# A change to a kernel

A Trainium2 kernel in raw Bass. Each change is traced through the code before it is run; then its result is given, and at the end why.

## The inputs

From the reference program:

~~~python
D_MODEL = 1024
BATCH = 1
SEQ = 512
DEPTH = 1
CHUNK = 64
Q_BLOCK = 128
MLA_HEADS = 8
MLA_NOPE = 64
MLA_ROPE = 32
MLA_QK = MLA_NOPE + MLA_ROPE
MLA_V = 64
Q_LORA = 256
KV_LORA = 128
ROPE_BASE = 10000.0
CA_HEADS = 8
CA_HEAD_DIM = 64
LEFT_CHUNKS = 8
BAND = (LEFT_CHUNKS + 1) * CHUNK
MAX_REL = 256
MLA_WIDTH = MLA_HEADS * MLA_V
CA_WIDTH = CA_HEADS * CA_HEAD_DIM
IN_WIDTHS = (Q_LORA, KV_LORA, MLA_ROPE, CA_WIDTH, CA_WIDTH, CA_WIDTH, D_MODEL, D_MODEL)
IN_WIDTH = Q_LORA + KV_LORA + MLA_ROPE + 3 * CA_WIDTH + 2 * D_MODEL
N_GROUPS = 4
EXPERTS_PER_GROUP = 8
N_EXPERTS = N_GROUPS * EXPERTS_PER_GROUP
TOP_K = 2
EXPERT_FF = 256
NORM_EPS = 1e-6
NEG_INF = -1e30
N_MOD = 6
D_MIX = 2 * D_MODEL
D_ATT = D_MIX // 2
ATT_HEAD_DIM = 64
ATT_HEADS = D_ATT // ATT_HEAD_DIM
ATT_STEPS = 128
DILATIONS = (1, 4, 16)
D_SSM = D_MIX - D_ATT
SSM_HEAD_DIM = 64
SSM_HEADS = D_SSM // SSM_HEAD_DIM
SSM_GROUPS = 2
SSM_STATE = 128
CONV_WIDTH = 4
CHUNK_2 = 128
NORM_EPS_2 = 1e-5
def setup_inputs(seed=0):
    out = dict(first_inputs(seed))
    for name, value in second_inputs(seed + 1).items():
        if name != "x":
            out[name + "_2"] = value
    return out
def setup_inputs(seed=0):
    import zlib
    import numpy as np
    out = dict(_drawn_inputs(seed))
    spreads = {}
    factors = {'g_mix': 3.245,
     'g_q': 8.0,
     'g_kv': 3.425,
     'b_re': 11.138,
     'conv_b_2': 3.549,
     'ln_b_2': 2.675,
     'b_rg': 5.2,
     'g_ffn': 2.872}
    for name, (base, spread) in spreads.items():
        noise = np.random.default_rng([zlib.crc32(name.encode()), seed]).standard_normal(out[name].shape)
        drawn = base * np.exp(spread * noise) if base else spread * noise
        out[name] = __import__('jax').numpy.asarray(drawn.astype(out[name].dtype))
    for name, factor in factors.items():
        out[name] = (out[name] * factor).astype(out[name].dtype)
    return out
~~~

## The kernel

This version passes the check below. Parts that the changes do not touch are left out, as marked.

~~~python
from contextlib import ExitStack
import numpy as np
import concourse.bass as bass
from concourse import mybir
F32 = mybir.dt.float32
F32R = mybir.dt.float32r
I32 = mybir.dt.int32
ALU = mybir.AluOpType
ACT = mybir.ActivationFunctionType
AX_X = mybir.AxisListType.X
P = 128
T = 512
TT = T // P
D = 1024
KT = D // P
# ... lines 16 to 20 left out
N_EXP, SLOTS = 32, 64
# ... lines 22 to 46 left out
def build(nc, xT_d, vec_d, rows_d, pos_d, rel_d, wr_d, wdt_d, pre_d, moe_d, post_d, out_d):
    ctx = ExitStack()
    with ctx:
        def sb(name, shape, dt=F32):
            return ctx.enter_context(nc.sbuf_tensor(name, shape, dt))
        def sem(name):
            return ctx.enter_context(nc.semaphore(name))
# ... lines 54 to 58 left out
        RA = sb("RA", [P, KT, T])
        RB, RBr = region("RB", [P, KT, T])
        RC, RCr = region("RC", [P, KT, T])
        RD, RDr = region("RD", [P, KT, T])
        RE, REr = region("RE", [P, KT, T])
        RF, RFr = region("RF", [P, KT, T])
        RG, RGr = region("RG", [P, KT, T])
        RH, RHr = region("RH", [P, KT, T])
        SB = sb("SB", [P, 2, T])
# ... lines 68 to 71 left out
        RINV = sb("RINV", [P, T])
        MASK = sb("MASK", [P, T])
        ident = sb("ident", [P, P])
        ones = sb("ones", [P, P])
# ... lines 76 to 79 left out
        small = sb("small", [P, 256])
# ... lines 81 to 86 left out
        ps = [ctx.enter_context(nc.psum_tensor(f"ps{i}", [P, T], F32)) for i in range(8)]
        ext_d = nc.dram_tensor("ext_scratch", [HG, 640], F32, kind="Internal").ap()
        exp_d = nc.dram_tensor("expert_rows", [N_EXP * SLOTS + MAX_OVER * P, D], F32, kind="Internal").ap()
        mod = small[:, 8:56]
        A1 = small[:, 56:64]
        A2 = small[:, 64:72]
        gt1h = small[:, 72:80]
        rowsum = small[:, 80:96]
        rsinv = small[:, 96:112]
# ... lines 96 to 101 stand in the diff
        def ada_rows(c):
            return RF[:, 4 + c % 2, :]
        def nmax(n, s):
            i = 140 + n % 2 * 2 + s
            return small[:, i:i + 1]
# ... lines 107 to 121 left out
        qbT, kbT = RC[:, 0:4, :], RC[:, 4:8, :]
# ... lines 123 to 125 left out
        RCf = RC[:, :, :].rearrange("p a b -> p (a b)")
        REf = RE[:, :, :].rearrange("p a b -> p (a b)")
        RFf = RF[:, :, :].rearrange("p a b -> p (a b)")
        RDf = RD[:, :, :].rearrange("p a b -> p (a b)")
# ... lines 130 to 143 left out
        earlier = OTK[:, 0, 256:256 + (TT - 1) * N_EXP].rearrange("p (t e) -> p t e", t=TT - 1)
# ... lines 145 to 156 left out
        v2 = REf.rearrange("p (t d) -> p t d", t=TT)
# ... lines 158 to 167 left out
        yt_full = sem("yt_full")
# ... lines 169 to 175 left out
        x_hi = sem("x_hi")
        x_lo = sem("x_lo")
# ... lines 178 to 195 left out
        sq_ready = sem("sq_ready")
        sq_used = sem("sq_used")
        rinv_ok = sem("rinv_ok")
        rinv_used = sem("rinv_used")
        h_ok = sem("h_ok")
        acc = sem("acc")
        ev = [sem("ev0"), sem("ev1")]
# ... lines 203 to 218 left out
        x1_ok = sem("x1_ok")
# ... lines 220 to 223 left out
        pos_full = sem("pos_full")
        list_ok = sem("list_ok")
        oh_ready = sem("oh_ready")
        got = sem("got")
        x_ev = sem("x_ev")
# ... lines 229 to 235 stand in the diff
        rope_ok = sem("rope_ok")
        ang_ok = sem("ang_ok")
        pos_in = sem("pos_in")
        zero_ok = sem("zero_ok")
# ... lines 240 to 274 left out
        def V(name, i=0, n=1):
            return vec[:, V_AT[name] + i:V_AT[name] + i + n]
        M_S1, M_G, M_O, M_Q2, M_XBC, M_Z, M_OUT = 0, 16, 40, 48, 72, 84, 100
        def home(m):
            return (m % 4) if m < M_Q2 else (m - M_Q2) % RING
# ... lines 280 to 316 left out
        def slot_base(i):
            return 16 * (M_Q2 // 4) if 4 <= i % MOE_SLOTS < 8 else 0
# ... lines 319 to 346 left out
        PE_H = PE_O + 8
        PE_Q2 = PE_H + 8
        PE_OT2 = PE_Q2 + 24
        PE_XBC = PE_OT2
        PE_XT = PE_XBC + 12
        PE_BT = PE_XT + 8
        PE_YT = PE_BT + 2
        PE_ZA = PE_YT + 8
        PE_ZS = PE_ZA + 8
# ... lines 356 to 362 stand in the diff
        def group_ops(g):
            if g == 0:
                return (lambda h, t: half(qbT, h)[:, t * P:(t + 1) * P], lambda h, w: half(kbT, h)[:, 0:w],
                        lambda h, j: vb[:, j, h * 64:h * 64 + 64], lambda h: bias_hc[:, h, :])
            if g == 1:
                return (lambda h, t: RD[:, h, t * P:(t + 1) * P], lambda h, w: RE[:, h, 0:w],
                        lambda h, j: va[:, j, h * 64:h * 64 + 64], lambda h: MASK[:, :])
            o = (g - 2) * HG
            return (lambda h, t: half(RC, h + o)[:, t * P:(t + 1) * P], lambda h, w: half(RD, h + o)[:, 0:w],
                    lambda h, j: v2[:, j, (h + o) * 64:(h + o) * 64 + 64], lambda h: RG[:, h, :])
# ... lines 373 to 379 left out
        ST_F, ST_AT, ST_SS, ST_VAR = 19, 27, 35, 43
# ... lines 381 to 383 left out
        def _(sp):
# ... lines 385 to 399 left out
            def load_tile(m):
                if m >= 4:
                    sp.wait_ge(*used(m - 4))
                elif m == 0:
# ... lines 404 to 429 left out
            sp.wait_ge(acc, PE_O + KT)
# ... lines 431 to 460 left out
            for n in range(N_POST):
                if n < 4:
                    sp.wait_ge(moe_used, N_FIRST + 8 + n_over * PAIR_TILES)
                elif n < RING:
                    sp.wait_ge(g_in[TT - 1], 32)
                else:
                    sp.wait_ge(*used(M_Q2 + n - RING))
                sp.dma_start(ring[:, n % RING, :], post_d[n]).then_inc(arrival(M_Q2 + n)[0], 16)
            for k in range(KT):
                sp.wait_ge(fin_ok, k + 1)
                sp.dma_start(out_d[k * P:(k + 1) * P, :], RC[:, k, :]).then_inc(out_done, 16)
            sp.wait_ge(out_done, 16 * KT)
        @block.tensor
        def _(pe):
            mm = nc.tensor.matmul
            e_state = [0]
# ... lines 477 to 483 stand in the diff
                k_n = free or KT
                for k in range(k_n):
                    last = mm(bank(e)[:, :], w[:, k * P:(k + 1) * P], x(k), start=(k == 0), stop=(k == k_n - 1))
                last.then_inc(acc, 1)
            def split_tile(out, m, x, first=True, last=True, ready=None, n_k=KT):
                xh, xl = x
                pe.wait_ge(w_split, m + 1)
                for k in range(n_k):
# ... lines 492 to 494 left out
                    mm(out, part(m)[:, w], xh(k), start=first and k == 0, stop=False)
                    mm(out, part(m)[:, w], xl(k), start=False, stop=False)
                    ins = mm(out, remainder(m)[:, w], xh(k), start=False, stop=last and k == n_k - 1)
                return ins
            def split_column(e, m, x, ready=None):
                free_bank(e)
                split_tile(bank(e)[:, :], m, x, ready=ready).then_inc(acc, 1)
            def split_two(e, m, x, ready):
# ... lines 503 to 506 left out
                for k in range(KT):
                    pe.wait_ge(*ready(k))
                    w = slice(k * P, (k + 1) * P)
                    for i in range(2):
                        out = bank(e + i)[:, :]
                        mm(out, part(m + i)[:, w], xh(k), start=(k == 0), stop=False)
                        mm(out, part(m + i)[:, w], xl(k), start=False, stop=False)
                        last = mm(out, remainder(m + i)[:, w], xh(k), start=False, stop=(k == KT - 1))
                        if k == KT - 1:
                            last.then_inc(acc, 1)
            def two(hi, lo):
                return (lambda k: hi[:, k, :]), (lambda k: lo[:, k, :])
            def split_pair_tok(e, m, x):
                xh, xl = x
                pe.wait_ge(w_split, m + 2)
                for t in range(TT):
                    if t % 2 == 0:
                        free_bank(e + t // 2)
                    out = bank(e + t // 2)[:, t % 2 * 256:t % 2 * 256 + 256]
# ... lines 526 to 531 left out
                    if t % 2:
                        last.then_inc(acc, 1)
            def stats(at, n, b, ks=None):
                for k in ks or range(n):
                    pe.wait_ge(sq_ready, at + k + 1)
                    mm(ps[b][:, :], ones[:, :], SQ[:, (at + k) % 2, :], start=(k == 0),
                       stop=(k == n - 1)).then_inc(sq_used, 1)
# ... lines 539 to 645 left out
            for t in range(TT):
                e = PE_U + 12 + t
                free_bank(e)
                mm(bank(e)[:, :], kvnT[:, t * P:(t + 1) * P], ring[:, 6, 512:1024], start=True,
                   stop=True).then_inc(acc, 1)
            split_pair_tok(PE_V[1], M_V + 2, h)
            pe.wait_ge(ev[0], PE_OT // 2)
            pe.wait_ge(ev[1], PE_OT // 2)
            pe.wait_ge(bias_in, 16)
            for h in range(HG):
                if h >= 2:
                    pe.wait_ge(flip_ev, h)
                mm(ps[4 + h % 2][:, :], flip[:, :], bias_hc[:, h, :], start=True, stop=True).then_inc(flip_full, 1)
# ... lines 659 to 665 left out
            for i in range(KT):
# ... lines 667 to 670 left out
                for s in range(2):
                    split_tile(ps[b + s][:, :], m + s, two(RBr, RGr)).then_inc(g_used, 1)
# ... lines 673 to 698 left out
            for i in range(KT):
# ... lines 700 to 711 left out
                last.then_inc(acc, 1)
# ... lines 713 to 719 left out
            pe.wait_ge(ev[0], PE_Q2 // 2)
            pe.wait_ge(ev[1], PE_Q2 // 2)
# ... lines 722 to 800 left out
            down(last_p + 1, dn_at(last_p + 1), n_over)
            pe.wait_ge(z_ev, 2 * EXP_PAIRS + n_over * 2)
            for t in range(TT):
                pe.wait_ge(y_ok, t + 1)
                for k in range(KT):
# ... lines 806 to 816 stand in the diff
            pe.wait_ge(ev[0], PE_OT2 // 2)
            pe.wait_ge(ev[1], PE_OT2 // 2)
            attend((2, 3))
            pe.wait_ge(p_ready, 4 * NU)
            pe.wait_ge(o_ready, 4 * PAIRS)
            for i in range(12):
                split_column(PE_XBC + i, M_XBC + i, two(RCr, RDr), ready=(lambda k: (x_lo, 8 + k + 1)) if i == 0 else None)
            pe.wait_ge(wdt_in, 16)
            for t in range(TT):
                for k in range(KT):
                    last = mm(ps[0][:, t * 16:t * 16 + 16], xT(k)[:, t * P:(t + 1) * P], wdt[:, k, :],
# ... lines 828 to 830 left out
            for i in range(8):
# ... lines 832 to 834 left out
                for c in range(4):
                    last = nc.tensor.transpose(bank(e)[:, c * P:(c + 1) * P],
                                               RG[:, hf * 4 + c, t * P:(t + 1) * P], ident[:, :])
                last.then_inc(acc, 1)
            pe.wait_ge(xbc_ok, 12)
            for g in range(2):
                e = PE_BT + g
                free_bank(e)
                for t in range(TT):
                    last = nc.tensor.transpose(bank(e)[:, t * P:(t + 1) * P], RF[:, g, t * P:(t + 1) * P], ident[:, :])
                last.then_inc(acc, 1)
            pe.wait_ge(adt_ok, 1)
            for c in range(TT):
                mm(ps[1][:, c * 16:c * 16 + 16], upper[:, :], adt_t[:, c, :], start=True, stop=True)
            for c in range(TT):
                last = mm(ps[1][:, 64 + c * 16:80 + c * 16], ones[:, :], adt_t[:, c, :], start=True, stop=True)
            last.then_inc(cs_full, 1)
            pe.wait_ge(ev[0], PE_YT // 2)
            pe.wait_ge(ev[1], PE_YT // 2)
            pe.wait_ge(cs_ok, 1)
            for c in range(TT):
                if c >= 1:
                    pe.wait_ge(y_tok, c)
                for g in range(2):
                    last = mm(ps[0][:, g * P:(g + 1) * P], RF[:, g, c * P:(c + 1) * P], RF[:, 2 + g, c * P:(c + 1) * P],
# ... lines 860 to 888 left out
            for i in range(8):
# ... lines 890 to 896 left out
                last.then_inc(acc, 1)
# ... lines 898 to 905 left out
            def mean(k):
                pe.wait_ge(r_ok, k + 1)
                return mm(ps[4][:, :], ones[:, :], RA[:, k, :], start=(k == 0), stop=(k == KT - 1))
            for i in range(KT):
                e = PE_OUT + i
                free_bank(e)
                for s, x in ((0, two(RDr, REr)), (1, two(RFr, RCr))):
                    last = split_tile(bank(e)[:, :], M_OUT + 2 * i + s, x, first=(s == 0), last=(s == 1),
                                      ready=(lambda k: (x_lo, 24 + KT * s + k + 1)) if i == 0 else None)
                    last.then_inc(*((acc, 1) if s else (half_used, 1)))
# ... lines 916 to 918 left out
            stats(ST_VAR, KT, 5)
# ... lines 920 to 923 left out
        def s1_dst(i):
            b = bank(PE_S1 + i)
# ... lines 926 to 936 left out
        def halves(ap):
            return ap.rearrange("p (a b) -> p a b", a=2)
        def v_dst(e, j):
            return [(vb[:, j % 2 * 2:j % 2 * 2 + 2, j // 2 * 256:j // 2 * 256 + 256], halves(bank(e)[:, :]))], 1.0
        def u_dst(c):
            b = bank(PE_U + c)
            if c < 4:
                return [(RD[0:64, 2 * c, :], b[0:64, :]), (RD[64:128, 2 * c + 1, :], b[64:128, :])], MLA_SCALE
            if c < 8:
                return [((OTK if c % 2 == 0 else PTB)[:, (c - 4) // 2, :], b[:, :])], MLA_SCALE
            if c < 12:
                j = c - 8
                return [(RE[0:64, 2 * j, :], b[0:64, :]), (RE[64:128, 2 * j + 1, :], b[64:128, :])], 1.0
            return [(va[:, c - 12, :], b[:, :])], 1.0
# ... lines 951 to 961 stand in the diff
            links = [0]
            def link(ins):
                links[0] += 1
                ins.then_inc(act_c, 1)
                act.wait_ge(act_c, links[0])
            def evict(e, what):
                pairs, scale = what
                act.wait_ge(acc, e + 1)
                for dst, src in pairs:
                    ins = A(dst, src, ACT.Copy, scale=scale)
                ins.then_inc(ev[e % 2], 1)
            def norm(idx, at, n, b, src, ready, eps):
                for k in range(n):
                    ready(k)
                    if at + k >= 2:
                        act.wait_ge(sq_used, at + k - 1)
                    A(SQ[:, (at + k) % 2, :], src(k), ACT.Square).then_inc(sq_ready, 1)
                root(idx, at, n, b, eps)
            def root(idx, at, n, b, eps):
                act.wait_ge(sq_used, at + n)
                if idx > 0:
                    act.wait_ge(rinv_used, idx)
                link(A(RINV[:, :], ps[b][:, :], ACT.Ln, scale=1.0 / (n * P), bias=eps))
                A(RINV[:, :], RINV[:, :], ACT.Exp, scale=-0.5).then_inc(rinv_ok, 1)
            def hi(m):
                s, count, tile = arrival(m)
                act.wait_ge(s, count)
                if m >= 4:
                    act.wait_ge(*used(m - 4))
                A(part(m), tile, ACT.Copy).then_inc(w_hi, 1)
            def attend(groups):
                first, last_n = groups[0] * NPU, (groups[-1] + 1) * NPU
                def soft(n):
# ... lines 995 to 997 left out
                    for s in range(2):
# ... lines 999 to 1001 left out
                        A(probs(n)[:, s, 0:w], ps[2 * (n % 2) + s][:, 0:w], ACT.Exp, scale=-1.0, bias=nmax(n, s),
                          accum_out=sums(n, s)).then_inc(p_ready, 1)
                def evict_o(pair):
                    act.wait_ge(pv_done, TT * (pair + 1))
                    A(OT_DST[pair // PAIRS][:, pair % PAIRS, :], ps[6][:, :], ACT.Copy).then_inc(o_raw, 1)
                def evict_pt(n):
# ... lines 1008 to 1011 left out
                    A(turned_probs(n)[:, 1, 0:w], ps[5][:, 0:w], ACT.Copy).then_inc(pt_ready[1], 1)
# ... lines 1013 to 1026 left out
            A(cpad[:, :, 0], V("c", 0, 8), ACT.Silu).then_inc(cact_ok, 1)
# ... lines 1028 to 1034 left out
            for k in range(KT):
                act.wait_ge(mod_h, k + 1)
                A(RBr[:, k, :], RD[:, k, :], ACT.Identity, bias=mod[:, k:k + 1]).then_inc(x_hi, 1)
                if k % 2:
                    A(RE[:, k, :], RD[:, k, :], ACT.Identity, bias=mod[:, k:k + 1]).then_inc(h_f, 1)
            for i in range(12):
                hi(i + 2)
                if i == 6:
                    act.wait_ge(ang_ok, 2)
                    A(sinT, sinT, ACT.Sin)
                    A(cosT, cosT, ACT.Sin).then_inc(rope_ok, 1)
                if i % 2:
                    evict(PE_S1 + i, s1_dst(i))
                if i == 7:
                    act.wait_ge(ev[0], 1)
                    norm(1, ST_Q, 2, 2, lambda k: qlT[:, k, :], lambda k: None, eps1)
                if i == 9:
                    act.wait_ge(ev[0], 2)
# ... lines 1053 to 1068 left out
            for k in range(KT):
                act.wait_ge(o_ready, PAIRS + k + 1 if k < PAIRS else 2 * PAIRS)
                A(REr[:, k, :], RH[:, k, :], ACT.Copy).then_inc(oab_hi, 1)
            for i in range(KT):
# ... lines 1073 to 1080 left out
                A(PB[:, i % 2, :], ps[b + 1][:, :], ACT.Tanh, scale=0.5).then_inc(g_tanh, 1)
                hi(M_G + 3 * i + 4)
            def x1_ready(k):
                if k + 2 < KT:
                    hi(M_O + k + 2)
                act.wait_ge(x1_ok, k + 1)
            act.wait_ge(zero_out, 16 * MAX_OVER)
            norm(3, ST_H2, KT, 2, lambda k: RA[:, k, :], x1_ready, eps1)
            for k in range(KT):
                act.wait_ge(mod_h, KT + k + 1)
                A(RB[:, k, :], RB[:, k, :], ACT.Identity, bias=mod[:, 24 + k:25 + k]).then_inc(h_ok, 1)
            for i in range(KT):
                e = PE_H + i
                feat = slice(i % 2 * T, i % 2 * T + T)
                act.wait_ge(acc, e + 1)
                A(h2_hi[:, i // 2, feat], bank(e)[:, :], ACT.Copy)
                A(h2_raw[:, i // 2, feat], bank(e)[:, :], ACT.Copy).then_inc(ev[i % 2], 1)
            act.wait_ge(sp1, 1)
            A(SB[:, 0, 32:52], SB[:, 0, 0:20], ACT.Exp).then_inc(sp2, 1)
            def gate(p, used_at, free_at=0):
# ... lines 1101 to 1103 left out
                A(sg[:, p % 2, :], ps[2 + p % 2][:, 0:256], ACT.Silu).then_inc(sg_done, 1)
            def turned_hidden(p, used_at, q=0):
# ... lines 1106 to 1108 left out
                A(hidT[:, p % 2, :, :], ps[2 + p % 2][:, 0:256].rearrange("p (f s) -> p f s", f=2),
                  ACT.Copy).then_inc(ht_ev, 1)
            def downs(p, used_at, q=0):
# ... lines 1112 to 1114 left out
                A(Z[:, p % 2, 0:T], ps[4][:, :], ACT.Copy).then_inc(z_ev, 1)
                act.wait_ge(moe_used, used_at)
                A(Z[:, p % 2, T:D], ps[5][:, :], ACT.Copy).then_inc(z_ev, 1)
# ... lines 1118 to 1141 left out
            turned_hidden(last_p + 1, N_FIRST, n_over)
            downs(last_p + 1, N_FIRST + 24 + n_over * PAIR_TILES, n_over)
            store(last_p + 1)
            for t in range(TT):
                act.wait_ge(g_in[t], 32)
# ... lines 1147 to 1160 stand in the diff
                A(RCr[:, k, :], RA[:, k, :], ACT.Copy).then_inc(x_hi, 1)
            act.wait_ge(pv_done, 4 * NPU)
            for i in range(13):
                if i < 12:
                    hi(M_XBC + i + 2)
                    if i >= 2:
                        act.wait_ge(conv_ok, i - 1)
                    act.wait_ge(acc, PE_XBC + i + 1)
                    ins = A(convbuf[i % 2][:, 3:T + 3], bank(PE_XBC + i)[:, :], ACT.Copy)
                    ins.then_inc(ev[i % 2], 1)
                if i >= 1:
                    act.wait_ge(conv_ok, i)
                    tile = RG[:, i - 1, :] if i - 1 < 8 else RF[:, i - 9, :]
                    A(tile, tile, ACT.Silu).then_inc(xbc_ok, 1)
            act.wait_ge(sp1, 2)
            link(A(tmp_t[:, :, :], tmp_t[:, :, :], ACT.Exp))
            A(aneg, rows[:, R_ALOG:R_ALOG + 16], ACT.Exp)
            A(tmp_t[:, :, :], tmp_t[:, :, :], ACT.Ln, bias=ones[:, 0:1]).then_inc(sp2, 1)
            for i in range(8):
                if i % 2:
                    e = PE_XT + i
                    evict(e, ([(RCf[:, (i // 2) * D + T:(i // 2) * D + D], bank(e)[:, :])], 1.0))
            evict(PE_BT + 1, ([(b_tok[:, 1, :, :], quad(bank(PE_BT + 1)[:, :]))], 1.0))
            act.wait_ge(cs_ok, 1)
            A(sd_t[:, :, :], cs_t[:, :, :], ACT.Exp)
            A(dec_t[:, :, :], tot_t[:, :, :], ACT.Exp)
            A(dte_t[:, :, :], tmp_t[:, :, :], ACT.Exp).then_inc(sp2, 1)
            for c in range(TT):
                for q in range(4):
                    act.wait_ge(dd_ok, 4 * c + q + 1)
                    A(decay[:, 4 * q:4 * q + 4, :], decay[:, 4 * q:4 * q + 4, :], ACT.Exp).then_inc(ee_ok, 1)
                for k in Z_SPLIT[c]:
                    act.wait_ge(skip_ok, TT)
                    A(RCr[:, k, :], RA[:, k, :], ACT.Copy).then_inc(x_hi, 1)
            for i in range(8):
                if i % 2:
                    e = PE_YT + i
                    evict(e, ([(RH[:, 4:8, (i // 2) * P:(i // 2 + 1) * P], quad(bank(e)[:, :]))], 1.0))
            def mix_parts(dst, src, first):
                for k in range(KT):
                    act.wait_ge(mixn, first + k + 1)
                    A(dst[:, k, :], src[:, k, :], ACT.Copy).then_inc(x_hi, 1)
            for i in range(16):
# ... lines 1204 to 1207 left out
                act.wait_ge(acc, e + 1)
                A(zbuf(i), bank(e)[:, :], ACT.Silu).then_inc(ev[e % 2], 1)
# ... lines 1210 to 1217 left out
            norm(7, ST_VAR, KT, 5, lambda k: RC[:, k, :], lambda k: act.wait_ge(cen_ok, k + 1), eps2)
        @block.vector
        def _(dve):
            v = nc.vector
            links = [0]
            def link(ins):
                links[0] += 1
                ins.then_inc(dve_c, 1)
                dve.wait_ge(dve_c, links[0])
            def evict(e, what):
                pairs, scale = what
                dve.wait_ge(acc, e + 1)
                for dst, src in pairs:
                    ins = v.tensor_scalar(dst, src, scale, None, ALU.mult) if scale != 1.0 else v.tensor_copy(dst, src)
                ins.then_inc(ev[e % 2], 1)
            def lo(m):
                dve.wait_ge(w_hi, m + 1)
                v.tensor_tensor(remainder(m), arrival(m)[2], part(m).bitcast(F32), ALU.subtract).then_inc(w_split, 1)
# ... lines 1236 to 1281 left out
            def angles(quarter, dst):
# ... lines 1283 to 1295 left out
                dve.sem_inc(ang_ok, 1)
# ... lines 1297 to 1302 left out
            dve.wait_ge(rinv_ok, 1)
            def h_rest(k):
                dve.wait_ge(x_hi, k + 1)
                v.scalar_tensor_tensor(RGr[:, k, :], RD[:, k, :], mod[:, k:k + 1], RBr[:, k, :].bitcast(F32),
                                       ALU.add, ALU.subtract).then_inc(h_lo[0], 1)
# ... lines 1308 to 1316 left out
            dve.sem_inc(rinv_used, 1)
            lo(1)
            for i in range(12):
# ... lines 1320 to 1326 left out
                if i == 7:
                    dve.wait_ge(rope_ok, 1)
                    dve.wait_ge(ev[1], 2)
# ... lines 1330 to 1333 left out
                if i in (9, 11):
                    for h in range((i - 9) * 2, (i - 9) * 2 + 4):
                        r = 64 if h % 2 == 0 else 32
                        ins = v.tensor_tensor(RE[r:r + 32, h, :], SB[0:32, 0, :], SB[0:32, 1, :], ALU.add)
                    link(ins)
                if i == 8:
                    dve.wait_ge(rinv_ok, 2)
                    dve.wait_ge(ev[1], 1)
# ... lines 1342 to 1345 left out
                    dve.sem_inc(rinv_used, 1)
                if i == 10:
                    dve.wait_ge(rinv_ok, 3)
                    v.scalar_tensor_tensor(kvnT, kvT, V("g_kv"), RINV[:, :], ALU.mult, ALU.mult).then_inc(lat_n, 1)
                    dve.wait_ge(lat_n, 3)
                    dve.sem_inc(rinv_used, 1)
# ... lines 1352 to 1356 left out
            v.tensor_tensor(mod[:, 16:40], ps[1][:, 0:24], V("b_ada", 16, 24), ALU.add).then_inc(mod_ok, 2)
# ... lines 1358 to 1362 left out
            for r in range(2):
                dve.wait_ge(ev[0], (PE_U + 4 + 2 * r) // 2 + 1)
                dve.wait_ge(ev[1], (PE_U + 5 + 2 * r) // 2 + 1)
                link(v.tensor_tensor(SB[:, 0, :], OTK[:, r, :], cosT, ALU.mult))
                link(v.tensor_tensor(SB[:, 1, :], PTB[:, r, :], sinT, ALU.mult))
                for h in range(4):
                    hh, o = 4 * r + h, 64 if h % 2 == 0 else 32
                    ins = v.tensor_tensor(RD[o:o + 32, hh, :], SB[32 * h:32 * h + 32, 0, :],
# ... lines 1371 to 1379 left out
            dve.sem_inc(lat_ok, 1)
            attend((0, 1))
            for k in range(KT):
# ... lines 1383 to 1385 left out
                v.tensor_tensor(RFr[:, k, :], RH[:, k, :], REr[:, k, :].bitcast(F32), ALU.subtract).then_inc(oab_lo, 1)
            for i in range(KT):
# ... lines 1388 to 1398 left out
                v.tensor_tensor(RHr[:, i, :], SB[:, i % 2, :], RDr[:, i, :].bitcast(F32),
                                ALU.subtract).then_inc(g_done, 1)
            for i in range(KT):
# ... lines 1402 to 1404 left out
                dve.wait_ge(acc, e + 1)
                v.scalar_tensor_tensor(RA[:, i, :], bank(e)[:, :], gt1h[:, i:i + 1], RA[:, i, :], ALU.mult,
                                       ALU.add).then_inc(x1_ok, 1)
                dve.wait_ge(x1_ok, i + 1)
                dve.sem_inc(ev[e % 2], 1)
# ... lines 1410 to 1413 left out
            dve.wait_ge(rinv_ok, 4)
# ... lines 1415 to 1419 left out
            dve.sem_inc(rinv_used, 1)
# ... lines 1421 to 1444 left out
            for t in range(TT):
                ins = v.tensor_tensor(el[:, t, :].rearrange("p (g e) -> p g e", g=4),
# ... lines 1447 to 1457 left out
            dve.sem_inc(mask_ok, 1)
            link(v.tensor_tensor(lane(0, 16).rearrange("p (t n) -> p t n", t=TT), L[:, :, 0:4],
                                 gmax.unsqueeze(2).to_broadcast([P, TT, 4]), ALU.subtract))
            v.tensor_tensor(lane(16, 4), top2, top1, ALU.subtract).then_inc(sp1, 1)
# ... lines 1462 to 1472 left out
            for t in range(TT):
                dve.wait_ge(ev[0], PE_H // 2 + t + 1)
                dve.wait_ge(ev[1], PE_H // 2 + t + 1)
                v.tensor_tensor(h2_lo[:, t, :], h2_raw[:, t, :], h2_hi[:, t, :].bitcast(F32),
                                ALU.subtract).then_inc(h2t_ok, 1)
# ... lines 1478 to 1492 left out
            def overflow_units():
# ... lines 1494 to 1518 left out
                for p in range(1, MAXPASS):
                    ins = v.tensor_scalar(et(posm, p), el, -1.0 - p * SLOTS, None, ALU.add)
                link(ins)
                link(v.memset(posm[:, MAXPASS * P:(MAXPASS * N_EXP + 1) * TT], -1.0))
                dve.sem_inc(list_ok, 1)
            def token_rows():
# ... lines 1525 to 1544 left out
                dve.sem_inc(rows_ok, 1)
# ... lines 1546 to 1564 left out
            with dve.Fori(0, n_over) as q:
                dve.wait_ge(got, 4 * QUADS + q * 4)
                for u in range(2):
                    block_no = dve.value_load(units[0:1, 0, bass.ds(q * 2 + u, 1)], min_val=0, max_val=MAXPASS * N_EXP)
                    ins = v.tensor_tensor(OHr[:, 0, :, u * SLOTS:(u + 1) * SLOTS],
# ... lines 1570 to 1572 left out
                ins.then_inc(oh_ready, 1)
# ... lines 1574 to 1579 left out
                hidden(last_p, last_p + q, q)
            hidden(last_p, last_p + n_over, n_over)
            hidden(last_p + 1, last_p + n_over, n_over)
            for t in range(TT):
                dve.wait_ge(g_in[t], 32)
# ... lines 1585 to 1608 stand in the diff
            def multiples(m, mask):
                link(v.tensor_scalar(dj, di, mask, None, ALU.bitwise_and))
                link(v.tensor_copy(df, dj))
                link(v.tensor_scalar(RH[:, 3 + m, :], df, 0.0, None, ALU.is_equal))
            def reached():
# ... lines 1614 to 1618 left out
            def logarithm():
                link(v.tensor_scalar(lnm, df, 0.0, NEG, ALU.is_equal, ALU.mult))
                link(v.tensor_scalar(RH[:, 3, :], df, 2.0, float(np.log(2.0)), ALU.is_equal, ALU.mult))
                link(v.tensor_scalar(RH[:, 4, :], df, 3.0, float(np.log(3.0)), ALU.is_equal, ALU.mult))
                link(v.tensor_tensor(lnm, lnm, RH[:, 3, :], ALU.add))
# ... lines 1624 to 1641 stand in the diff
            link(v.memset(convbuf[1][:, 0:3], 0.0))
            for i in range(12):
                buf = convbuf[i % 2]
                lo(M_XBC + i + 2)
                tile = RG[:, i, :] if i < 8 else RF[:, i - 8, :]
                dve.wait_ge(ev[i % 2], PE_XBC // 2 + i // 2 + 1)
                link(v.tensor_scalar(tile, buf[:, 0:T], V("conv_w", 4 * i), V("conv_b", i), ALU.mult, ALU.add))
                for w in range(1, 4):
                    ins = v.scalar_tensor_tensor(tile, buf[:, w:w + T], V("conv_w", 4 * i + w), tile, ALU.mult, ALU.add)
                    if w < 3:
                        link(ins)
                ins.then_inc(conv_ok, 1)
# ... lines 1654 to 1658 left out
            dve.sem_inc(sp1, 1)
# ... lines 1660 to 1663 left out
            dve.sem_inc(adt_ok, 1)
            for i in range(8):
                if i % 2 == 0:
                    e = PE_XT + i
                    evict(e, ([(RCf[:, (i // 2) * D:(i // 2) * D + T], bank(e)[:, :])], 1.0))
            evict(PE_BT, ([(b_tok[:, 0, :, :], quad(bank(PE_BT)[:, :]))], 1.0))
# ... lines 1670 to 1672 left out
            link(v.tensor_tensor(tmp_t, tot_t, cs_t, ALU.subtract))
            dve.sem_inc(cs_ok, 1)
# ... lines 1675 to 1679 left out
            for c in range(TT):
# ... lines 1681 to 1687 left out
                for q in range(4):
                    dve.wait_ge(csb_full, 4 * c + q + 1)
                    for h in range(4):
                        ins = v.tensor_scalar(decay[:, 4 * q + h, :], ps[2 + q % 2][:, h * P:(h + 1) * P],
                                              cs_t[:, c, 4 * q + h:4 * q + h + 1], 0.0, ALU.subtract, ALU.min)
                    ins.then_inc(dd_ok, 1)
                dve.wait_ge(skip_ok, c + 1)
                dve.wait_ge(yd_full, c + 1)
                for g in range(2):
                    yt = y_tokT[:, c, 8 * g:8 * g + 8, :]
                    ins = v.tensor_tensor(yt, yt, h8(ps[4 + g][:, :]), ALU.add)
                link(ins)
                if c > 0:
                    dve.wait_ge(yo_full, c)
                    for g in range(2):
                        ins = v.tensor_tensor(y_off[:, 8 * g:8 * g + 8, :], h8(ps[g][:, :]),
# ... lines 1704 to 1706 left out
                dve.sem_inc(y_tok, 1)
                if c < TT - 1:
                    dve.wait_ge(st_full, c + 1)
                    for g in range(2):
                        sv = h8(state[:, g, :])
                        if c == 0:
                            ins = v.tensor_copy(sv, h8(ps[6 + g][:, :]))
                        else:
                            link(v.tensor_tensor(sv, sv, heads(dec_t[:, c, :], 8 * g), ALU.mult))
                            ins = v.tensor_tensor(sv, sv, h8(ps[6 + g][:, :]), ALU.add)
                    link(ins)
                    dve.sem_inc(state_ok, 1)
# ... lines 1719 to 1722 left out
            def mix_square(i):
                at = ST_AT + i
                dve.wait_ge(mixp, i + 1)
                dve.wait_ge(sq_used, at - 1)
                tile = RB[:, i, :] if i < KT else RH[:, i - KT, :]
                v.tensor_tensor(SQ[:, at % 2, :], tile, tile, ALU.mult).then_inc(sq_ready, 1)
            def mix_norm(idx, reg, gain):
                dve.wait_ge(rinv_ok, idx)
# ... lines 1731 to 1734 left out
                dve.sem_inc(rinv_used, 1)
# ... lines 1736 to 1743 left out
            for i in range(KT):
# ... lines 1745 to 1748 left out
                dve.wait_ge(acc, e + 1)
# ... lines 1750 to 1752 left out
                dve.sem_inc(ev[e % 2], 1)
# ... lines 1754 to 1758 left out
            dve.wait_ge(rinv_ok, 8)
            for k in range(KT):
                link(v.scalar_tensor_tensor(RC[:, k, :], RC[:, k, :], V("ln_g", k), RINV[:, :], ALU.mult, ALU.mult))
                v.tensor_scalar(RC[:, k, :], RC[:, k, :], V("ln_b", k), None, ALU.add).then_inc(fin_ok, 1)
        @block.gpsimd
        def _(pool):
            g = nc.gpsimd
            links = [0]
            def link(ins):
                links[0] += 1
                ins.then_inc(pool_c, 1)
# ... lines 1770 to 1783 left out
            pool.sem_inc(consts, 1)
# ... lines 1785 to 1789 left out
            for k in range(1, KT, 2):
                pool.wait_ge(h_f, k // 2 + 1)
                g.tensor_tensor(RGr[:, k, :], RE[:, k, :], RBr[:, k, :].bitcast(F32), ALU.subtract).then_inc(h_lo[1], 1)
# ... lines 1793 to 1798 left out
            pool.sem_inc(zero_ok, 1)
            pool.wait_ge(flip_ev, HG + 1)
            g.memset(bias_hc[0:64, :, 448:512], NEG).then_inc(bias_ok, 1)
            pool.wait_ge(sq_used, ST_H2)
# ... lines 1803 to 1811 left out
            pool.sem_inc(rows_ok, 1)
# ... lines 1813 to 1818 left out
            def remainders(dst, hi_r, src, first, ks):
                for k in ks:
                    pool.wait_ge(x_hi, first + k + 1)
                    g.tensor_tensor(dst[:, k, :], src[:, k, :], hi_r[:, k, :].bitcast(F32), ALU.subtract).then_inc(x_lo, 1)
# ... lines 1823 to 1832 left out
            for t in range(TT):
                pool.wait_ge(ev[0], (PE_XT + 2 * t) // 2 + 1)
                pool.wait_ge(ev[1], (PE_XT + 2 * t) // 2 + 1)
# ... lines 1836 to 1856 left out
            pool.wait_ge(ev[0], PE_ZA // 2)
            pool.wait_ge(ev[1], PE_ZA // 2)
            for i in range(16):
                e = PE_ZA + i
                tile = RB[:, i, :] if i < KT else RH[:, i - KT, :]
                pool.wait_ge(ev[e % 2], e // 2 + 1)
# ... lines 1863 to 1930 left out
~~~

## The check

Each version is built for the chip and then run in the instruction-level simulator with its race detector on. The run must end, and the outputs must be finite and agree with the reference within bounds. A version can fail by a data race, a semaphore race, a deadlock, NaN or inf, wrong values, a read of memory that it has not written, or a refusal by the build. The simulator fills memory that was never written with NaN and refuses most reads of bytes that still belong to an earlier tile.

## Change 1, to the kernel above

~~~diff
--- before.py
+++ after.py
@@ -96,6 +96,7 @@
         eps1 = small[:, 112:113]
         eps2 = small[:, 113:114]
         cnt = small[:, 114:118]
+        rcol = small[:, 114:118]
         aneg = small[:, 120:136]
         tok_w = small[:, 144:152].rearrange("p (j t) -> p j t", j=2)
         tok_row = small[:, 152:160].bitcast(I32)
@@ -229,7 +230,9 @@
         sg_done = sem("sg_done")
         hid_done = sem("hid_done")
         z_ev = sem("z_ev")
-        x2_ok = sem("x2_ok")
+        sum_ok = sem("sum_ok")
+        col_full = sem("col_full")
+        col_ok = sem("col_ok")
         lnm_ok = sem("lnm_ok")
         dt_full = sem("dt_full")
         mod_ok = sem("mod_ok")
@@ -356,7 +359,7 @@
         PE_OUT = PE_ZS + 8
         assert all(e % 2 == 0 for e in (PE_U, PE_OT, PE_O, PE_H, PE_Q2, PE_OT2, PE_XBC, PE_XT, PE_BT, PE_YT, PE_ZA))
         def bank(e):
-            return ps[6 + e % 2]
+            return ps[(6, 7, 4, 5)[(e - PE_Q2) % 4]] if PE_Q2 <= e < PE_OT2 else ps[6 + e % 2]
         def half(ap, h):
             return ap[(h % 2) * 64:(h % 2) * 64 + 64, h // 2, :]
         bias_hc = ring[:, 4:8, :].rearrange("p a (b c) -> p (a b) c", b=2)
@@ -477,7 +480,9 @@
             def free_bank(e):
                 assert e == e_state[0], (e, e_state[0])
                 e_state[0] += 1
-                if e >= 2:
+                if PE_Q2 + 4 <= e < PE_OT2:
+                    pe.wait_ge(ev[e % 2], e // 2 - 1)
+                elif e >= 2 and not PE_Q2 + 2 <= e < PE_OT2:
                     pe.wait_ge(ev[e % 2], e // 2)
             def column(e, w, x, free=None):
                 free_bank(e)
@@ -806,11 +811,19 @@
                     last = nc.tensor.transpose(ps[k][:, t * P:(t + 1) * P], top_rows[1][:, t, k * P:(k + 1) * P], ident[:, :])
                     if t == TT - 1:
                         last.then_inc(yt_full, 1)
-            stats(ST_F, KT, 0)
             xT = lambda k: RA[:, k, :]
             x2 = two(RBr, RFr)
             split_two(PE_Q2, M_Q2, x2, lambda k: (x_lo, k + 1))
-            for i in range(2, 16):
+            split_column(PE_Q2 + 2, M_Q2 + 2, x2)
+            pe.wait_ge(sum_ok, 2)
+            for a in range(2):
+                mm(ps[0][:, :], ones[:, :], RD[:, a, :], start=(a == 0), stop=(a == 1)).then_inc(sq_used, KT // 2)
+            split_column(PE_Q2 + 3, M_Q2 + 3, x2)
+            pe.wait_ge(rinv_ok, 5)
+            for t in range(TT):
+                last = mm(ps[1][:, t:t + 1], RINV[:, t * P:(t + 1) * P], ident[:, 0:1], start=True, stop=True)
+            last.then_inc(col_full, 1)
+            for i in range(4, 16):
                 split_column(PE_Q2 + i, M_Q2 + i, x2)
             for i in range(16, 24, 2):
                 split_pair_tok(PE_Q2 + i, M_Q2 + i, x2)
@@ -951,11 +964,11 @@
         def q2_dst(i):
             b = bank(PE_Q2 + i)
             if i < 8:
-                return [(RC[:, i, :], b[:, :])], 0.125
-            if i < 16:
-                return [(RD[:, i - 8, :], b[:, :])], 1.0
+                return RC[:, i, :], b[:, :], 0.125
+            return RD[:, i - 8, :], b[:, :], 1.0
+        def v2_dst(i, a):
             j = i - 16
-            return [(v2[:, j % 2 * 2:j % 2 * 2 + 2, j // 2 * 256:j // 2 * 256 + 256], halves(b[:, :]))], 1.0
+            return v2[:, j % 2 * 2 + a, j // 2 * 256:j // 2 * 256 + 256], bank(PE_Q2 + i)[:, a * 256:a * 256 + 256]
         @block.scalar
         def _(act):
             A = nc.scalar.activation
@@ -1147,14 +1160,24 @@
                 A(top_rows[0][:, t, :], top_rows[0][:, t, :], ACT.Copy, scale=tok_w[:, 0, t:t + 1]).then_inc(yw_ok, 1)
             hi(M_Q2)
             hi(M_Q2 + 1)
-            norm(4, ST_F, KT, 0, lambda k: RA[:, k, :], lambda k: act.wait_ge(x1_ok, KT + k + 1), eps1)
             for k in range(KT):
-                act.wait_ge(x2_ok, k + 1)
-                A(RBr[:, k, :], RA[:, k, :], ACT.Copy).then_inc(x_hi, 1)
+                act.wait_ge(x1_ok, KT + k + 1)
+                A(RBr[:, k, :], RA[:, k, :], ACT.Copy, scale=V("g_final", k)).then_inc(x_hi, 1)
+                A(RD[:, k, :], RA[:, k, :], ACT.Square).then_inc(sq_ready, 1)
+            hi(M_Q2 + 2)
+            hi(M_Q2 + 3)
+            root(4, ST_F, KT, 0, eps1)
             for i in range(24):
-                hi(M_Q2 + i + 2)
-                if i % 2:
-                    evict(PE_Q2 + i, q2_dst(i))
+                if i >= 2:
+                    hi(M_Q2 + i + 2)
+                if i >= 16:
+                    act.wait_ge(col_ok, 1)
+                    act.wait_ge(acc, PE_Q2 + i + 1)
+                    for a in range(2):
+                        dst, src = v2_dst(i, a)
+                        t = i % 2 * 2 + a
+                        ins = A(dst, src, ACT.Copy, scale=rcol[:, t:t + 1])
+                    ins.then_inc(ev[i % 2], 1)
             attend((2, 3))
             act.wait_ge(s_full, 4 * NU)
             for k in range(KT):
@@ -1585,24 +1608,31 @@
                 dve.wait_ge(yw_ok, t + 1)
                 v.scalar_tensor_tensor(top_rows[1][:, t, :], top_rows[1][:, t, :], tok_w[:, 1, t:t + 1],
                                        top_rows[0][:, t, :], ALU.mult, ALU.add).then_inc(y_ok, 1)
-            for k in range(KT):
-                dve.wait_ge(yt_full, k + 1)
-                v.scalar_tensor_tensor(RA[:, k, :], ps[k][:, :], mod[:, 40 + k:41 + k], RA[:, k, :], ALU.mult,
-                                       ALU.add).then_inc(x1_ok, 1)
-            lo(M_Q2)
-            lo(M_Q2 + 1)
-            dve.wait_ge(x1_ok, 2 * KT)
-            dve.wait_ge(rinv_ok, 5)
             for k in range(KT + 1):
                 if k < KT:
-                    v.scalar_tensor_tensor(RA[:, k, :], RA[:, k, :], V("g_final", k), RINV[:, :], ALU.mult,
-                                           ALU.mult).then_inc(x2_ok, 1)
+                    dve.wait_ge(yt_full, k + 1)
+                    v.scalar_tensor_tensor(RA[:, k, :], ps[k][:, :], mod[:, 40 + k:41 + k], RA[:, k, :], ALU.mult,
+                                           ALU.add).then_inc(x1_ok, 1)
+                if k == 1:
+                    lo(M_Q2)
+                    lo(M_Q2 + 1)
                 if k:
                     dve.wait_ge(x_hi, KT + k)
-                    v.tensor_tensor(RFr[:, k - 1, :], RA[:, k - 1, :], RBr[:, k - 1, :].bitcast(F32),
-                                    ALU.subtract).then_inc(x_lo, 1)
-            dve.wait_ge(x2_ok, KT)
-            dve.sem_inc(rinv_used, 1)
+                    v.scalar_tensor_tensor(RFr[:, k - 1, :], RA[:, k - 1, :], V("g_final", k - 1),
+                                           RBr[:, k - 1, :].bitcast(F32), ALU.mult, ALU.subtract).then_inc(x_lo, 1)
+            dve.wait_ge(sq_ready, ST_F + KT)
+            v.tensor_tensor(RD[:, 0:4, :], RD[:, 0:4, :], RD[:, 4:8, :], ALU.add).then_inc(sum_ok, 1)
+            dve.wait_ge(sum_ok, 1)
+            v.tensor_tensor(RD[:, 0:2, :], RD[:, 0:2, :], RD[:, 2:4, :], ALU.add).then_inc(sum_ok, 1)
+            lo(M_Q2 + 2)
+            lo(M_Q2 + 3)
+            dve.wait_ge(rinv_ok, 5)
+            def scaled(i):
+                dst, src, scale = q2_dst(i)
+                dve.wait_ge(acc, PE_Q2 + i + 1)
+                v.scalar_tensor_tensor(dst, src, scale, RINV[:, :], ALU.mult, ALU.mult).then_inc(ev[i % 2], 1)
+            for k in range(KT):
+                v.scalar_tensor_tensor(RA[:, k, :], RA[:, k, :], V("g_final", k), RINV[:, :], ALU.mult, ALU.mult)
             di = OTK[:, 0, :].bitcast(I32)
             dj = OTK[:, 1, :].bitcast(I32)
             df = RH[:, 2, :]
@@ -1624,18 +1654,25 @@
                 link(v.tensor_tensor(lnm, lnm, RH[:, 4, :], ALU.add))
                 dve.sem_inc(lnm_ok, 1)
             for i in range(24):
-                lo(M_Q2 + i + 2)
-                if i == 2:
+                if i >= 2:
+                    lo(M_Q2 + i + 2)
+                if i == 4:
+                    dve.wait_ge(col_full, 1)
+                    v.tensor_copy(rcol, ps[1][:, 0:TT]).then_inc(col_ok, 1)
+                if i == 5:
                     dve.wait_ge(delta_ok, 1)
                     multiples(0, 3)
-                if i == 3:
+                if i == 6:
                     multiples(1, 15)
-                if i == 4:
+                if i == 7:
                     reached()
-                if i == 5:
+                if i == 8:
                     logarithm()
-                if i % 2 == 0:
-                    evict(PE_Q2 + i, q2_dst(i))
+                if i < 16:
+                    scaled(i)
+            dve.wait_ge(ev[0], PE_OT2 // 2)
+            dve.wait_ge(ev[1], PE_OT2 // 2)
+            dve.sem_inc(rinv_used, 1)
             attend((2, 3))
             dve.wait_ge(pv_done, 4 * NPU)
             link(v.memset(convbuf[0][:, 0:3], 0.0))
~~~

### Trace

1. Hunks in order.
- Names: `rcol` aliases `small[:, 114:118]`, the bytes of `cnt`.
- Semaphores: `x2_ok` goes; `sum_ok`, `col_full` and `col_ok` arrive.
- `bank(e)`: for PE_Q2 <= e < PE_OT2 the banks cycle ps[6], ps[7], ps[4], ps[5].
- `free_bank`: no wait at PE_Q2+2 and PE_Q2+3; from PE_Q2+4 it waits `e // 2 - 1`.
- PE: `stats(ST_F, KT, 0)` goes; two ones-matmuls over RD go to ps[0]; four one-column matmuls of RINV go to ps[1][:, 0:4].
- Destinations: `q2_dst` returns one triple; `v2_dst` handles i >= 16.
- ACT: writes RBr from RA scaled by g_final and squares into RD; `hi(M_Q2+2)` and `hi(M_Q2+3)` come early; `root` is called alone; v2 evictions use `rcol`.
- DVE: the x1 loop is merged with the RFr loop; RD is summed; RA is scaled in place; `scaled(i)` evicts i < 16; `rinv_used` moves to after the evictions.

2. Counts of the square sums. ST_F is 19, so 19 units precede. ACT adds 8 to `sq_ready`, giving 27, which meets `dve.wait_ge(sq_ready, ST_F + KT)`. DVE folds RD 8 -> 4 -> 2 tiles; the `sum_ok` wait at 1 separates the two additions, so the second does not read stale words. PE waits `sum_ok` 2 and adds 2 x 4 to `sq_used`, giving 27, which `root` waits for. The scale 1/(8*128) matches a sum over 1024 features. The next user, ST_AT = 27, continues from the same count.

3. The columns. `mm(ps[1][:, t:t + 1], RINV[:, t*P:(t+1)*P], ident[:, 0:1])` gives element m = RINV[0, t*128+m]; the ones-matmul makes every RINV row equal, so this is the per-token factor. Each of the four carries `start=True`. By the Trainium skill's PSUM page that clears bits and not data, so earlier columns survive. DVE copies them after `col_full`, and ACT reads `rcol` after `col_ok`. For i = 16, 17, ... `t = i % 2 * 2 + a` equals v2's token tile. Whether `cnt` is dead by then rests on lines left out.

4. Tile splits and deadlock. ACT issues hi for Q2+0, 1, 2, 3, then 4..25 from i = 2..23: 26 tiles in order. DVE issues lo for 0, 1 inside the merged loop at k == 1, 2, 3 after the sums, then 4..25. PE needs the third tile for PE_Q2+2, and it follows the sums, which depend only on ACT's loop. PE then needs `rinv_ok` 5, which ACT's root gives once the ones-matmuls are done. For PE_Q2+4, PE waits ev[0] at PE_Q2/2 + 1, which `scaled(0)` supplies; DVE reaches that after `rinv_ok` 5. No cycle appears in the printed lines. The last entries, e = PE_Q2+22 and +23, wait for evictions four entries earlier, matching a four-bank rotation.

5. RINV and RA lifetime. DVE scales RA after `sq_ready` 27, so ACT's reads for both the RBr copy and the Square are finished. `rinv_used` rises only after both ev semaphores reach PE_OT2/2, which covers all `scaled` reads; the `col_full` wait at i = 4 covers PE's reads of RINV. This closes.

6. Which PSUM banks hold live data while the merged DVE loop runs? PE transposes write `ps[k]` for all k = 0..7, and `last.then_inc(yt_full, 1)` fires at t == TT-1. DVE reads ps[0] at trip k = 0, ps[6] at trip k = 6 and ps[7] at trip k = 7:
`v.scalar_tensor_tensor(RA[:, k, :], ps[k][:, :], mod[:, 40 + k:41 + k], RA[:, k, :], ...)`.
DVE by hand:
- trip 0: read ps[0], x1_ok 9.
- trip 1: read ps[1], x1_ok 10, lo(M_Q2), lo(M_Q2+1), wait x_hi 9, write RFr[0], x_lo 1.
- trip 2: read ps[2], wait x_hi 10, x_lo 2.
- trip 6: read ps[6], x_lo 6.
- trip 7: read ps[7], x_lo 7. Trip 8: x_lo 8.

So x_lo reaches 1 five trips before ps[6] is read.

7. When does PE write ps[6] next? Formerly `stats(ST_F, KT, 0)` stood first, and x_lo rose only after `dve.wait_ge(x1_ok, 2 * KT)`; both are removed. Now the next PE work is `split_two(PE_Q2, M_Q2, x2, lambda k: (x_lo, k + 1))`. Its loop at k = 0 does `pe.wait_ge(*ready(k))`, that is x_lo >= 1, then `mm(out, part(m + i)[:, w], xh(k), start=(k == 0), stop=False)` with out = bank(PE_Q2) = ps[6] for i = 0 and bank(PE_Q2+1) = ps[7] for i = 1. That whole-bank overwrite is allowed once trip 1 of DVE is done, while y for k = 6 and 7 still waits unread in ps[6] and ps[7].

8. Does any other wait hold PE back? `free_bank(PE_Q2)` waits ev[0] at PE_Q2/2, met by evictions of e < PE_Q2; the x1 reads do not increment ev. The w_split wait at M_Q2+2 is met at DVE trip 1, before x_lo 1. `yt_full` is incremented by PE itself. The head of `split_two` (lines 503 to 506) is left out, but the printed arguments carry only e, m, x and x_lo, and the printed lines show no PE wait on x1_ok. Nothing printed orders DVE's read of ps[6] before PE's write.

9. How does it come out in time? After x_lo 1, DVE trips 2..5 each read PSUM, wait for ACT's copy of the next tile and subtract. PE meanwhile needs only one wait to start in ps[6]. The overwrite therefore comes ahead of trip 6 in ordinary timing, and x1 for tiles 6 and 7 would take partial matmul sums. DVE reads of ps[6] and ps[7] also meet PE's writes for later k; the PSUM page of the Trainium skill calls same-bank access of two engines at once a collision.

10. Remaining places. ps[4] and ps[5] at PE_Q2+2 and +3 follow x_lo 8, past DVE's reads of them. ps[0] follows `sum_ok`; ps[1] follows `rinv_ok` 5. The new RD, RBr and RFr writes now start while PE may still transpose `top_rows[1]` for later k; where `top_rows` lies is left out, so nothing is claimed there.

11. Weighing. Arithmetic, counts and rotation hold, and no new operand looks illegal. The fault is the per-tile x_lo release: PE may write ps[6] and ps[7] from x_lo 1, while DVE's reads at trips 6 and 7 are unordered with it. Wrong values would follow, but the race detector should meet the unordered accesses first. Forecast: a data race on PSUM banks 6 and 7 between the TensorE matmuls of PE_Q2 and the VectorE x1 reads.

Verdict before the run: it fails with a data race (chance of passing: 6 in 100).

### Result

The version failed with a data race.

~~~text
PsumBankConflict: PSUM bank conflict (core 0): DVE READ(ps6) and the earlier PE WRITE(ps6) both use PSUM bank 6, partitions 0-31, and nothing orders them: the earlier instruction is PE instruction #3000 and engine DVE is only synchronized with PE instructions through #2990.
Prior Instruction I-4890 :  PE Matmult out=[dt.float32@ps6_set:[[512, 128], [1, 512]]] in=[dt.float32r@RB_r_set+512:[[4096, 128], [1, 512]], dt.float32r@ring_r_set+128:[[12288, 128], [1, 128]]] start_tensor_calc=False stop_tensor_calc=False tile_size=(128, 128) tile_position=(0, 0) 
Current Instruction I-11002 : DVE TensorScalarPtr wait:S[yt_full]>=7 out=[dt.float32@RA_set+3072:[[4096, 128], [1, 512]]] in=[dt.float32@ps6_set:[[512, 128], [1, 512]], dt.float32@small_set+54:[[256, 128], [1, 1]], dt.float32@RA_set+3072:[[4096, 128], [1, 512]]] op0=AluOpType.mult reverse0=False op1=AluOpType.add reverse1=False apply_transpose=False is_tensor_scalar_addr=False is_scalar_tensor_tensor=True is_tensor_tensor_scan=False negate_second_output=False  update:S[x1_ok]++1
~~~

## Trying a fix

Step 7 found it: PE instruction #3000 writes ps6 for PE_Q2, unordered with DVE's read behind yt_full 7. PE must wait for x1_ok 16. Separately, ACT's eviction 17 can increment ev[1] unordered with DVE's eviction 15; ACT should first wait for DVE's eight per semaphore.

~~~diff
--- before.py
+++ after.py
@@ -814,4 +814,5 @@
             xT = lambda k: RA[:, k, :]
             x2 = two(RBr, RFr)
+            pe.wait_ge(x1_ok, 2 * KT)
             split_two(PE_Q2, M_Q2, x2, lambda k: (x_lo, k + 1))
             split_column(PE_Q2 + 2, M_Q2 + 2, x2)
@@ -1173,4 +1174,6 @@
                 if i >= 16:
                     act.wait_ge(col_ok, 1)
+                    act.wait_ge(ev[0], PE_Q2 // 2 + 8)
+                    act.wait_ge(ev[1], PE_Q2 // 2 + 8)
                     act.wait_ge(acc, PE_Q2 + i + 1)
                     for a in range(2):
~~~

x1_ok 16 follows all eight PSUM reads, so the writes of ps6 and ps7 are ordered; DVE and ACT reach it without this PE work, so no cycle arises. The ev waits need only scaled(0) to scaled(15), whose hi tiles ACT has already issued. Remaining risk: left-out lines around cnt and rcol, or reuse of RINV and small, could hide another fault. Chance of passing: 80 in 100.

The patched version passed the check.

The pass confirms that ordering PE behind all eight x1 reads removes the reported race; the patched version was not run on a chip. The first edit cures the fault and gives up the overlap of the first `split_two` matmuls with DVE's trips 2 to 7. The two `ev` waits were not tested alone. The `ev[0]` wait is not needed: PE_Q2+16 waits for `w_split` M_Q2+18, and DVE reaches `lo(M_Q2 + 17)` only after `scaled(14)`. Without the `ev[1]` wait ACT's eviction 17 is ordered neither after `scaled(15)` nor after the `ev[1]` wait of PE_Q2+19. Bank data would still be safe, because before PE_Q2+19 PE waits for `w_split` M_Q2+20, and DVE reaches `lo(M_Q2 + 19)` only after `scaled(15)`.

## Why change 1 failed

The rule, from the PSUM page of the Trainium skill and from the check's message: two engines must not use one bank in the same 32-partition quadrant with nothing ordering them. Before the change, `dve.wait_ge(x1_ok, 2 * KT)` preceded every `x_lo` increment, so PE could not reach ps[6] or ps[7] before DVE's reads were done.

A chip could be harmed: tile 6 could be read after being overwritten, or the two engines could collide in the bank (not run).

The trace in hindsight. The forecast was right. Steps 6 and 7 decided it, and both hold. The result settles the order of events in step 9 for ps[6]: the PE write came before the DVE read. The ps[7] half of the finding follows from the same code but is not named by the message. Step 8 rested on printed lines while the head of `split_two` is left out; the message shows that nothing there orders the pair. Steps 4 and 11 passed the counts without seeing that ACT's eviction 17 and DVE's `scaled(15)` both raise `ev[1]` with nothing ordering them. Steps 3 and 10 left `cnt` and `top_rows` open, and the pass of the patched version shows no fault there in the simulator.

To carry over. When a whole-phase wait is replaced by per-tile releases, list the PSUM banks still unread at the first release and compare them with the first banks the released matmuls write.
